# A change to a kernel

A Trainium2 kernel in raw Bass. Each change is traced through the code before it is run; then its result is given, and at the end why.

## The inputs

From the reference program:

~~~python
D_MODEL = 1024
BATCH = 1
SEQ = 512
DEPTH = 1
MIX_WIDTH = D_MODEL
DA_HEADS = 4
DA_QK_DIM = 64
DA_V_DIM = 2 * DA_QK_DIM
DA_WIDTH = DA_HEADS * DA_V_DIM
RET_HEADS = 4
RET_QK_DIM = 64
RET_V_DIM = 2 * RET_QK_DIM
RET_WIDTH = RET_HEADS * RET_V_DIM
Q_BLOCK = 128
RET_CHUNK = 128
EPS = 1e-6
DA_Q_COLS = DA_HEADS * 2 * DA_QK_DIM
DA_K_COLS = DA_HEADS * 2 * DA_QK_DIM
DA_V_COLS = DA_WIDTH
DA_G_COLS = DA_WIDTH
RET_Q_COLS = RET_HEADS * RET_QK_DIM
RET_K_COLS = RET_HEADS * RET_QK_DIM
RET_V_COLS = RET_WIDTH
RET_G_COLS = RET_WIDTH
IN_WIDTH = DA_Q_COLS + DA_K_COLS + DA_V_COLS + DA_G_COLS + RET_Q_COLS + RET_K_COLS + RET_V_COLS + RET_G_COLS
CONV_WIDTH = D_MODEL
CONV_K = 3
N_Q_HEADS = 16
N_KV_HEADS = 4
HEAD_DIM = 64
ATTN_WIDTH = N_Q_HEADS * HEAD_DIM
KV_WIDTH = N_KV_HEADS * HEAD_DIM
WINDOW = 128
BLOCK = 128
N_BRANCHES = 2
NEG_INF = -1e30
IN_COLS = sum(IN_SIZES)
SPLIT_POINTS = tuple(int(c) for c in np.cumsum(IN_SIZES)[:-1])
_drawn_inputs = setup_inputs
def setup_inputs(seed=0):
    out = dict(first_inputs(seed))
    for name, value in second_inputs(seed + 1).items():
        if name != "x":
            out[name + "_2"] = value
    return out
def setup_inputs(seed=0):
    import zlib
    import numpy as np
    out = dict(_drawn_inputs(seed))
    spreads = {}
    factors = {'norm_w': 3.102,
     'q_norm_w': 8.0,
     'k_norm_w': 8.0,
     'lambda_q1': 64.0,
     'lambda_q2': 3.71,
     'lambda_k2': 5.695,
     'subln_w': 8.0,
     'q_norm_g_2': 39.417,
     'k_norm_g_2': 33.595,
     'sinks_2': 64.0,
     'gate_b_2': 64.0,
     'norm_g_2': 3.589}
    for name, (base, spread) in spreads.items():
        noise = np.random.default_rng([zlib.crc32(name.encode()), seed]).standard_normal(out[name].shape)
        drawn = base * np.exp(spread * noise) if base else spread * noise
        out[name] = __import__('jax').numpy.asarray(drawn.astype(out[name].dtype))
    for name, factor in factors.items():
        out[name] = (out[name] * factor).astype(out[name].dtype)
    return out
~~~

## The kernel

This version passes the check below. Parts that the changes do not touch are left out, as marked.

~~~python
from contextlib import ExitStack
import concourse.bass as bass
from concourse import mybir
F32 = mybir.dt.float32
F32R = mybir.dt.float32r
I32 = mybir.dt.int32
ALU = mybir.AluOpType
ACT = mybir.ActivationFunctionType
AXX = mybir.AxisListType.X
P = 128
S = 512
ST = S // P
D = 1024
KC = D // P
EPS = 1e-6
LAMBDA_INIT = 0.8 - 0.6
HD = 64
QK_SCALE = HD ** -0.5
DA_HEADS = 4
RET_HEADS = 4
KV_HEADS = 4
GROUP = 4
TAB = (2 * ST - 1) * P
CENTRE = (ST - 1) * P
BIG = 1e30
R_GATE = 3 * KC
R_KW = R_GATE + 2 * KC
ROWS = R_KW + 5
SLOTS = 4
SPLIT_AHEAD = 3
RSQRT_SEED = 0x5F3759DF
NAT, TRA = "natural", "transposed"
(U_K, U_Q, U_V, U_RQK, U_RV, U_GA, U_GR, U_O0, U_O1, U_KV, U_Q20, U_Q21, U_Z0, U_Z1) = range(14)
U_CONV = 14
U_AOUT = U_CONV + KC
U_COUT = U_AOUT + KC // 4
UNITS = U_COUT + KC // 4
GATES = 4 * UNITS
(A11, A12, A22, S1, S2, S3, S4) = range(7)
LEFT = [(0, 0, 0), (0, 4, 0), (0, 4, 256), (1, 4, 256), (1, 0, 0), (1, 0, 256), (1, 4, 0)]
ORIGINAL = {A11: (0, 0), A12: (1, 0), S4: (1, 1)}
SUM = {S1: 0, S2: 1, S3: 2, A22: 3}
GATE_ORDER = [A11, A12, S2, S1, S4, S3, A22]
GROUPS = 3
PAIRS = KC // 2
PRODUCTS = 7 * PAIRS
FINAL = GATES + PRODUCTS
PIECES = FINAL + 2 * len(LEFT)
RING = 2 * SLOTS
EARLY = 2
BANK_OF = [0, 2, 1, 3, 0, 1, 2]
ADDS = [1, 1, 1, 0, 4, 3, 1]
COMBINED = {A11: 0, A12: 1, S2: 2, S1: 3, S4: 4, S3: 6, A22: 7}
LEAD = 5
SX_AT = [(1, 1), (0, 0), (0, 1), (1, 0)]
ROUNDED_BY_ACT = GATES + EARLY + SLOTS
ROUND_AT = {n: max(n - GATES - LEAD, (n - ROUNDED_BY_ACT) // 2 + 1) for n in range(ROUNDED_BY_ACT, PIECES)}
LOW_BY_DMA = []
ROUNDED_AT = {n: [n + SPLIT_AHEAD] for n in range(GATES - SPLIT_AHEAD)}
ROUNDED_AT.update({GATES - 3: [GATES, GATES + 1], GATES - 2: [GATES + 2], GATES - 1: [GATES + 3], GATES: [GATES + 4, GATES + 5]})
COPY_AT = [*range(4 * U_GA, 4 * U_O0), *range(4 * U_Z0, 4 * U_Z1)]
SUM_AT = [4 * U_Z1 + 4 + 3 * i for i in range(4 * GROUPS)]
def lows_split(n):
    return sum(m not in LOW_BY_DMA for m in range(n + 1))
def slot_of(n):
    if n < GATES:
        return n % SLOTS
    return RING + n - GATES if n < GATES + EARLY else (n - GATES - EARLY) % RING
def landings(n):
    return sum((2 if GATES <= m < FINAL else 1) * (slot_of(m) == slot_of(n)) for m in range(n + 1))
def added(product, s, i=0):
    return 2 * sum(ADDS[:product]) + s * ADDS[product] + i + 1
CV, CB, CC, CZ, Q2, K2, Z2, G2 = 0, 1024, 2048, 3072, 4096, 5120, 5632, 6656
# ... lines 74 to 88 left out
UNIT = [unit_columns(u) for u in range(UNITS)]
NATURAL_BEFORE = [sum(UNIT[v][0] == NAT for v in range(u)) for u in range(UNITS)]
DA_STEPS = DA_HEADS * ST
WIN_STEPS = ST * KV_HEADS
DA_FIRST = 4 * U_RQK
RET_FIRST = DA_STEPS + 6
RET_NORMS = (RET_FIRST + 3, RET_FIRST + 5, RET_FIRST + 9, RET_FIRST + 11)
WIN_FIRST = 4 * U_Z0 + 5
XS_HOOKS = (7, 7, 8, 9)
XD_HOOKS = (10, 11, 12, 13, 14, 15, 16, 18)
TURNS = [("KT", U_Q, 0, 3), ("QT", U_V, 0, 4), ("KT2", U_Q20, 0, 3), ("QT2", U_Q21, 0, 3), ("QT2", U_Z0, 4, 4)]
# ... lines 100 to 125 left out
    for kind, unit, first, later in TURNS:
# ... lines 127 to 184 left out
def tiles_wait(n, half):
    k, phase = divmod(2 * (n - WIN_FIRST) + half, 3)
    return half == 1 and 0 <= k < WIN_STEPS + 2 and phase in (0, 1)
def splits_wait(n, half):
    k, phase = divmod(2 * (n - WIN_FIRST) + half, 3)
    return half == 1 and 0 <= k < WIN_STEPS + 2 and phase == 2
STEPS = {(n, half): steps_after(n, half) for n in range(PIECES) for half in range(2)}
BANK_T_USERS = ("KT", "QT", "TW", "F", "KT2", "QT2", "TP")
T_USE = {}
# ... lines 194 to 198 left out
def tiles_done(n, half):
    u, q = divmod(n, 4)
    if n >= GATES:
        return []
    if UNIT[u][0] == TRA:
        return [(u, q)] if half == 1 else []
    return [(u, 2 * half), (u, 2 * half + 1)] if q == 3 else []
def build(nc, a):
    with ExitStack() as ctx:
        def sb(name, shape, dt=F32, stack=ctx):
            return stack.enter_context(nc.sbuf_tensor(name, shape, dt))
        def sem(name):
            return ctx.enter_context(nc.semaphore(name))
# ... lines 212 to 292 left out
        x1 = sb("x1", [P, ST, D], stack=two)
# ... lines 294 to 354 left out
        v_sum = spare[:, 0:2, 256:512]
        def quarter(t, row, col):
            return t[:, 4 * col:4 * col + 4, row * 256:row * 256 + 256]
        BANK_ORDER = (0, 2, 1, 3)
        def left_of(hi, lo, s_hi, s_lo, product):
            source, chunk, token = LEFT[product]
            return [t[:, chunk:chunk + 4, token:token + 256] for t in ((hi, lo), (s_hi, s_lo))[source]]
        def pair_of(t, c, r):
            return t[:].rearrange("p (h k) s -> p k h s", h=2)[:, c, :, r * 256:r * 256 + 256]
        def w_block(group, row, col):
            w, c = (("w_in_2", G2), ("w_in_2", G2 + D), ("w_out_2", 0))[group]
            return a[w][0, 512 * row:512 * row + 512, c + 512 * col:c + 512 * col + 512]
        def right_of(group, product):
            if product in ORIGINAL:
                return w_block(group, *ORIGINAL[product])
            return w_sums[4 * group + SUM[product]]
        def ring(n):
            slot = slot_of(n)
            raw, hi, lo = ((w_raw, w_hi, w_lo), (w_raw2, w_hi2, w_lo2), (w_raw3, w_hi3, w_lo3))[slot // SLOTS]
            return [t[:, slot % SLOTS, :] for t in (raw, hi, lo)]
        def ring_parts(n, i):
            t = ring(n)[i]
            if n >= FINAL:
                return [t.rearrange("p (k c) -> p k c", k=2)]
            return [t[:, 512 * g:512 * g + 512].rearrange("p (k c) -> p k c", k=4) for g in range(2)]
        def sources(n):
            if n >= FINAL:
                product, h = divmod(n - FINAL, 2)
                return [right_of(2, product)[256 * h:256 * h + 256, :].rearrange("(k p) c -> p k c", p=P)]
            c, i = divmod(n - GATES, 7)
            return [right_of(g, GATE_ORDER[i])[:, c * P:(c + 1) * P].rearrange("(k p) c -> p k c", p=P) for g in range(2)]
        def wait_room(eng, n):
            if n >= GATES + EARLY + RING:
                eng.wait_ge(piece_done, n - RING + 1)
            elif n >= ROUNDED_BY_ACT:
                eng.wait_ge(piece_done, GATES)
            elif n >= GATES + EARLY:
                eng.wait_ge(piece_done, n - EARLY - SLOTS + 1)
            elif n >= GATES:
                eng.wait_ge(piece_done, 4 * U_COUT)
            elif n >= SLOTS:
                eng.wait_ge(piece_done, n - SLOTS + 1)
        def q2(h):
            if h < 8:
                return q2_stack[:, h, :].rearrange("p (s q) -> p s q", s=ST)
            return (yc_hi if h < 12 else yc_lo)[:, 2:2 + ST, (h % 4) * P:(h % 4 + 1) * P]
        def halves(c):
            return (slice(0, HD), slice(HD, P))[::1 - 2 * c]
        def two_keys(block):
            return score[:].rearrange("p b (h k) -> p h b k", h=2)[:, :, :, block * P:(block + 1) * P]
        def own_scores(rows_):
            return rows_.rearrange("p (h b) k -> p h b k", h=2)
        stage2 = prob2[:].rearrange("p a b s -> p (a b s)").rearrange("p (t s) -> p t s", t=4)
        proj = ctx.enter_context(nc.psum_tensor("proj", [P, SLOTS, S], F32))
        score = ctx.enter_context(nc.psum_tensor("score", [P, 2, S], F32))
        bank_t = ctx.enter_context(nc.psum_tensor("bank_t", [P, S], F32))
        bank_o = ctx.enter_context(nc.psum_tensor("bank_o", [P, S], F32))
        def o2_heads(rows_, odd):
            return bank_o[rows_, :].rearrange("p (c odd q) -> p c odd q", c=2, odd=2)[:, :, odd, :]
# ... lines 414 to 420 left out
        w_split = sem("w_split")
        piece_done = sem("piece_done")
        natural_done = sem("natural_done")
        evacuated = [sem(f"evacuated{b}") for b in range(SLOTS)]
# ... lines 425 to 453 left out
        rec2_done = sem("rec2_done")
        v2_hi_done = sem("v2_hi_done"); pT_done = sem("pT_done"); pT_hi_done = sem("pT_hi_done"); pT_split = sem("pT_split")
        av2_done = sem("av2_done")
        o2_low = sem("o2_low")
        o2_summed = sem("o2_summed")
        o2_gated = sem("o2_gated")
        o2_split = sem("o2_split"); yc_done = sem("yc_done"); merged = sem("merged")
        cv_zero = sem("cv_zero")
        act_chain = sem("act_chain"); dve_chain = sem("dve_chain"); pool_chain = sem("pool_chain")
        w_copied = sem("w_copied"); w_gathered = [sem(f"w_gathered{i}") for i in range(GROUPS)]
        minus_done = sem("minus_done"); low_landed = [sem(f"low_landed{i}") for i in range(len(LOW_BY_DMA))]
        sx_summed = sem("sx_summed"); sx_hi_done = sem("sx_hi_done"); sx_split = sem("sx_split")
        u_copied = sem("u_copied"); combined = sem("combined")
        logits_done = sem("logits_done"); gated = sem("gated"); m_hi_done = sem("m_hi_done")
        s_summed = sem("s_summed"); s_hi_done = sem("s_hi_done"); s_split = sem("s_split")
        first_tile = sem("first_tile"); p1_copied = sem("p1_copied"); x_added = sem("x_added")
        out_written = sem("out_written")
        sums_of_w = nc.dram_tensor("w_sums", [512, 4 * GROUPS * 512], F32, kind="Internal").ap()
        w_sums = [sums_of_w[:, 512 * i:512 * i + 512] for i in range(4 * GROUPS)]
        def wait_tile(eng, u, j):
            if UNIT[u][0] == NAT and j < 3:
                eng.wait_ge(natural_done, 3 * NATURAL_BEFORE[u] + j + 1)
            else:
                eng.wait_ge(piece_done, 4 * u + j + 1)
        def wait_evacuated(eng, u, j):
            eng.wait_ge(evacuated[j], u + 1)
        def wait_block(eng, product, s):
            if s == 0:
                eng.wait_ge(first_tile, product + 1)
            else:
                eng.wait_ge(piece_done, FINAL + 2 * product + 2)
        def bank(u, j):
            return proj[:, j, :]
        turn_banks = [bank_t, bank_o]
        xt_banks = [score[:, 0, :], score[:, 1, :], bank_o[:], bank_t[:]]
        xd_banks = xt_banks[0:3]
        block_banks = [[score[:, 0, :], score[:, 1, :]], [proj[:, 0, :], proj[:, 1, :]], [bank_t[:], bank_o[:]], [proj[:, 2, :], proj[:, 3, :]]]
        gate_banks = [block_banks[b][s].rearrange("p (g s) -> p g s", g=2) for b in BANK_ORDER for s in range(2)]
        N_PARAMS = 18
        block = ctx.enter_context(nc.Block())
        @block.sync
        def _(sp):
            def load_piece(n):
                u, q = divmod(n, 4)
                raw, landed = ring(n)[0], raw_landed[slot_of(n)]
                if n >= GATES:
                    for dst, src in zip(ring_parts(n, 0), sources(n)):
                        sp.dma_start(dst, src).then_inc(landed, 16)
                    return
                kind, cols = UNIT[u]
                if kind == NAT:
                    w, c = cols[0]
                    src = a[w][0, 256 * q:256 * q + 256, c:c + 512].rearrange("(k p) c -> p k c", p=P)
                    dst = raw.rearrange("p (k c) -> p k c", k=2)
                else:
                    w, c = cols[q]
                    src = a[w][0, :, c:c + P].rearrange("(k p) c -> p k c", p=P)
                    dst = raw.rearrange("p (k c) -> p k c", k=KC)
                sp.dma_start(dst, src).then_inc(landed, 16)
            for i in range(4):
                cols_i = slice(256 * i, 256 * i + 256)
                sp.dma_start(x_in[:, :, cols_i], a["x"][0, :, cols_i].rearrange("(s p) c -> p s c", p=P)).then_inc(x_landed[i], 16)
                load_piece(i)
            def load_parameters():
                sp.dma_start(rows[0:R_GATE, :], a["conv_w_2"][0].rearrange("k (t p) -> (k t) p", p=P)).then_inc(params, 16)
                sp.dma_start(rows[R_GATE:R_KW, :], a["gate_b_2"].rearrange("o (t p) -> (o t) p", p=P)).then_inc(params, 16)
                for i, w in enumerate(("k_norm_w", "q_norm_w", "k_norm_g_2", "q_norm_g_2")):
                    for h in range(2):
                        sp.dma_start(rows[R_KW + i:R_KW + i + 1, h * HD:(h + 1) * HD], a[w]).then_inc(params, 16)
                sp.dma_start(rows[ROWS - 1:ROWS, :], a["subln_w"]).then_inc(params, 16)
                for i, w in enumerate(("lambda_q1", "lambda_q2", "lambda_k1", "lambda_k2")):
                    sp.dma_start(lam_v[:, i, :], a[w][0, :].partition_broadcast(P)).then_inc(params, 16)
                for i, w in enumerate(("ret_decay_fwd", "ret_decay_bwd")):
                    sp.dma_start(dec[:, 4 * i:4 * i + 4], a[w][0, :].partition_broadcast(P)).then_inc(params, 16)
                sp.dma_start(sink[:], a["sinks_2"][0, :].partition_broadcast(P)).then_inc(params, 16)
            load_parameters()
            def copy_block(i):
                t, group = divmod(i, GROUPS)
                sp.dma_start(w_sums[4 * group + t], w_block(group, *((0, 0), (1, 1), (1, 1), (1, 0))[t])).then_inc(w_copied, 16)
            for n in range(SLOTS, PIECES):
                if n == GATES:
                    for group in range(2):
                        sp.wait_ge(w_gathered[group], 16 * 4)
                if n == FINAL:
                    sp.wait_ge(w_gathered[2], 16 * 4)
                wait_room(sp, n)
                load_piece(n)
                if n in COPY_AT:
                    copy_block(COPY_AT.index(n))
            for row, col, product, i in ((0, 0, A12, 0), (1, 1, S3, 1), (1, 0, S3, 2), (0, 1, S4, 0)):
                for s in range(2):
                    sp.wait_ge(x_added, added(product, s, i))
                    t = 2 * row + s
                    sp.dma_start(a["out"][0, t * P:(t + 1) * P, col * 512:(col + 1) * 512],
                                 x1[:, t, col * 512:(col + 1) * 512]).then_inc(out_written, 16)
            sp.wait_ge(out_written, 16 * 2 * ST)
        @block.gpsimd
        def _(pool):
            pool.memset(ident[:], 0.0).then_inc(pool_chain, 1)
            pool.wait_ge(pool_chain, 1)
            pool.affine_select(out=ident[:], in_=ident[:], compare_op=ALU.not_equal, fill=1.0, base=0,
                               pattern=[[-1, P]], channel_multiplier=1).then_inc(setup, 1)
            pool.iota(table[:, 0, :].bitcast(I32), pattern=[[1, TAB]], base=-CENTRE, channel_multiplier=-1).then_inc(setup, 1)
            def prepare_mask():
                pool.wait_ge(piece_done, 4 * U_KV)
                pool.memset(mask[:], 0.0).then_inc(pool_chain, 1)
                pool.wait_ge(pool_chain, 2)
                pool.affine_select(out=mask[:], in_=mask[:], compare_op=ALU.is_ge, fill=BIG, base=P,
                                   pattern=[[-1, 2 * P]], channel_multiplier=1).then_inc(pool_chain, 1)
                pool.wait_ge(pool_chain, 3)
                pool.affine_select(out=mask[:], in_=mask[:], compare_op=ALU.is_ge, fill=BIG, base=-1,
                                   pattern=[[1, 2 * P]], channel_multiplier=-1).then_inc(setup_mask, 1)
            def round_piece(n):
                raw, hi, _ = ring(n)
                pool.wait_ge(raw_landed[slot_of(n)], 16 * landings(n))
                wait_room(pool, n)
                pool.tensor_scalar(hi, raw, 1.0, 1.0, ALU.mult, ALU.mult).then_inc(hi_done, 1)
            def part_keys(m):
# ... lines 572 to 575 left out
                if m:
                    pool.wait_ge(av2_done, m)
                for c, (op, base, pattern, step) in enumerate(blocks):
                    pool.affine_select(out=pT_hi[:, c, :, :], in_=pT[:, 0, :, :], compare_op=op, fill=0.0,
                                       base=base, pattern=pattern, channel_multiplier=step)
                pool.wait_ge(pT_done, m + 1)
                for c, (op, base, pattern, step) in enumerate(blocks):
                    last = pool.affine_select(out=pT_lo[:, c, :, :], in_=pT[:, 1, :, :], compare_op=op, fill=0.0,
                                              base=base, pattern=pattern, channel_multiplier=step)
                last.then_inc(pT_split, 1)
            def gather(i):
                group, step = divmod(i, 4)
                t = (0, 2, 1, 3)[step]
                if i == 0:
                    pool.wait_ge(w_copied, 16 * 4 * GROUPS)
                if step >= 2:
                    pool.wait_ge(w_gathered[group], 16 * step)
                source = (w_block(group, 0, 1), w_sums[4 * group], w_block(group, 0, 1), w_sums[4 * group + 1])[t]
                pool.dma_start(w_sums[4 * group + t], source, accum_op=ALU.add).then_inc(w_gathered[group], 16)
            def gather_low(n):
                i = LOW_BY_DMA.index(n)
                pool.wait_ge(minus_done, i + 1)
                for part_of_low, source in zip(ring_parts(n, 2), sources(n)):
                    pool.dma_start(part_of_low, source, accum_op=ALU.add).then_inc(low_landed[i], 16)
# ... lines 600 to 618 left out
        def _(act):
# ... lines 620 to 622 left out
            def done(ins):
                chain[0] += 1
                ins.then_inc(act_chain, 1)
                act.wait_ge(act_chain, chain[0])
            def take_xt(m):
                b, c = divmod(m, KC)
                act.wait_ge(xt_done, m + 1)
                if m == KC + 4:
                    act.wait_ge(ssq_done, 3 * ST)
                act.activation(x_raw[b][0][:, c, :], xt_banks[c % 4], ACT.Copy, scale=norm_cols[:, m:m + 1]).then_inc(xt_hi_done, 1)
            def row_squares(s):
                for i in range(4):
                    act.wait_ge(x_landed[i], 16)
                act.activation(sq_x[:, s, :], x_in[:, s, :], ACT.Square, accum_out=ssq[:, s:s + 1]).then_inc(ssq_done, 1)
# ... lines 637 to 642 left out
            def square(dst, src, buffers=1):
                if squares[0] >= buffers:
                    act.wait_ge(sq_used, squares[0] - buffers + 1)
                act.activation(dst, src, ACT.Square).then_inc(sq_done, 1)
                squares[0] += 1
            def distance_table(h):
                act.activation(table[:, h % 2, :], diff[:], ACT.Abs, scale=2.0 ** (-8.0 * (h + 1) / DA_HEADS)).then_inc(distance_done, 1)
            def round_block(n):
                raw, hi, _ = ring(n)
                act.wait_ge(raw_landed[slot_of(n)], 16 * landings(n))
                wait_room(act, n)
                act.activation(hi, raw, ACT.Copy).then_inc(block_hi_done, 1)
                if n in LOW_BY_DMA:
                    act.wait_ge(block_hi_done, n - ROUNDED_BY_ACT + 1)
                    act.activation(ring(n)[2], hi.bitcast(F32), ACT.Copy, scale=-1.0).then_inc(minus_done, 1)
            def take_first(c):
                act.wait_ge(yc_done, KC)
                if c:
                    act.wait_ge(combined, 7 * (c - 1) + COMBINED[S2])
                act.wait_ge(piece_done, GATES + 7 * c + 1)
                act.activation(u_sum, gate_banks[7 * c % 8], ACT.Copy).then_inc(u_copied, 1)
            def take_tanh(c, r):
                act.wait_ge(combined, 7 * c + COMBINED[(S4, A22)[r]])
                for h in range(2):
                    for g in range(2):
                        t = KC * g + c + 4 * h
                        x = logit[:, r, h, g, :]
                        last = act.activation(x, x, ACT.Tanh, bias=half_b[:, t:t + 1], scale=0.5 - h)
                last.then_inc(logits_done, 1)
            def round_merged(c, r):
                act.wait_ge(gated, 6 * c + 3 * r + 3)
                act.activation(pair_of(m_hi, c, r)[:, r:2, :], pair_of(part, c, r)[:, r:2, :], ACT.Copy).then_inc(m_hi_done, 1)
            def gate_step(x):
# ... lines 676 to 690 left out
                if x == PRODUCTS + 1:
                    act.wait_ge(piece_done, FINAL)
                if PRODUCTS + 1 <= x < PRODUCTS + 3:
                    for k in (2 * (x - PRODUCTS - 1), 2 * (x - PRODUCTS - 1) + 1):
# ... lines 695 to 698 left out
            def take_low(m):
                act.wait_ge(av2_done, m + 1)
                if m:
                    act.wait_ge(o2_gated, m)
                for odd in range(2):
                    act.activation(o2_sum[odd * HD:(odd + 1) * HD, :, :], o2_heads(slice(HD, P), odd), ACT.Copy).then_inc(o2_low, 1)
            def take_retention(m):
                act.wait_ge(rt_done, m + 1)
                if m == 6:
                    act.wait_ge(av_done, DA_STEPS)
                dst = rkT[:, m, :] if m < 2 else q_decT[:, m - 2, :] if m < 6 else rqT[:, m - 6, :]
                act.activation(dst, score[:, m % 2, :], ACT.Copy).then_inc(rt_free, 1)
            for n in range(PIECES):
                for half in range(2):
# ... lines 713 to 779 left out
                    if n == FINAL + 2 * A11 + 1:
                        wait_block(act, A11, half)
                        act.wait_ge(combined, 7 * PAIRS)
                        act.activation((th2, acc)[half][:], block_banks[0][half], ACT.Copy).then_inc(p1_copied, 1)
                    if n >= GATES and half == 1:
                        gate_step(n - GATES)
# ... lines 786 to 793 left out
                    for kind, m in STEPS[(n, half)]:
# ... lines 795 to 862 left out
                        elif kind == "QT2":
                            act.wait_ge(t_done, T_USE[(kind, m)] + 1)
                            for c in range(2):
                                here, _ = halves(c)
                                act.activation(q2(2 * m + c)[here, :, :], bank_t[here, :].rearrange("p (s q) -> p s q", s=ST),
                                               ACT.Copy, scale=q2ws[here, :]).then_inc(qk2_hi_done, 1)
                        elif kind == "S2":
                            if m >= KV_HEADS:
                                act.wait_ge(scores2, m + 1)
# ... lines 872 to 891 left out
                            act.activation(pT[:, 0, :, :], bank_t[:].rearrange("p (r x) -> p r x", r=GROUP), ACT.Copy).then_inc(pT_hi_done, 1)
                    if (n, half) == (4 * U_V, 0):
                        act.wait_ge(diff_done, 1)
                        act.wait_ge(rs_turned, 1)
                        distance_table(0)
                        distance_table(1)
                    if (n, half) == (4 * U_RQK + 1, 0):
                        act.wait_ge(decay_arg, 1)
                        act.activation(ret_c[:], ret_c[:], ACT.Exp).then_inc(decay_done, 1)
                    if (n, half) == (4 * U_RQK + 2 + RET_HEADS, 0):
                        act.wait_ge(decay_arg, 1 + RET_HEADS)
                        act.activation(dmat[:], dmat[:], ACT.Exp).then_inc(decay_done, 1)
                    if (n, half) == (4 * U_GR + 3, 1):
                        act.wait_ge(scores_done, DA_STEPS)
                        act.dma_start(x1[:], a["x"][0].rearrange("(t p) d -> p t d", p=P)).then_inc(x_again, 16)
        @block.vector
        def _(dve):
            chain = [0]
            def done(ins):
                chain[0] += 1
                ins.then_inc(dve_chain, 1)
                dve.wait_ge(dve_chain, chain[0])
            def rsqrt(n, width):
                v, y, t = rs_v[:, 0:n], rs_y[:, 0:n], rs_t[:, 0:n]
                done(dve.tensor_scalar(v, v, 1.0 / width, EPS, ALU.mult, ALU.add))
                done(dve.tensor_scalar(t.bitcast(I32), v.bitcast(I32), 1, None, ALU.logical_shift_right))
                done(dve.tensor_scalar(y.bitcast(I32), t.bitcast(I32), -1.0, float(RSQRT_SEED), ALU.mult, ALU.add))
                for _ in range(3):
                    done(dve.scalar_tensor_tensor(out=t, in0=y, scalar=-0.5, in1=y, op0=ALU.mult, op1=ALU.mult))
                    done(dve.tensor_tensor(t, t, v, ALU.mult))
                    done(dve.scalar_tensor_tensor(out=y, in0=t, scalar=1.5, in1=y, op0=ALU.add, op1=ALU.mult))
            def take_xt_low(m):
                b, c = divmod(m, KC)
                dve.wait_ge(xt_hi_done, m + 1)
                dve.scalar_tensor_tensor(out=x_raw[b][1][:, c, :], in0=xt_banks[c % 4], scalar=norm_cols[:, m:m + 1],
                                         in1=x_raw[b][0][:, c, :].bitcast(F32), op0=ALU.mult, op1=ALU.subtract).then_inc(xt_split, 1)
            def split_piece(n):
                if n < ROUNDED_BY_ACT:
                    dve.wait_ge(hi_done, n + 1)
                else:
                    dve.wait_ge(block_hi_done, n - ROUNDED_BY_ACT + 1)
                raw, hi, lo = ring(n)
                dve.tensor_tensor(lo, raw, hi.bitcast(F32), ALU.subtract).then_inc(w_split, 1)
# ... lines 935 to 941 left out
            def prepare_columns():
                dve.wait_ge(params, 16 * N_PARAMS)
                dve.wait_ge(rows_turned, 1)
                done(dve.tensor_copy(cols[:], score[:, 0, 0:ROWS]))
                done(dve.tensor_tensor_reduce(lam_j[:], lam_v[:, 0, :], lam_v[:, 2, :], 1.0, 0.0, ALU.mult, ALU.add, lam_s[:, 0:1]))
                dve.tensor_tensor_reduce(lam_j[:], lam_v[:, 1, :], lam_v[:, 3, :], 1.0, 0.0, ALU.mult, ALU.add,
                                         lam_s[:, 1:2]).then_inc(lam_sum, 1)
                dve.tensor_scalar(qws[:], qw, QK_SCALE, None, ALU.mult).then_inc(weights_ready, 1)
# ... lines 950 to 971 left out
            def prepare_distances():
                dve.wait_ge(setup, 2)
                dve.tensor_copy(diff[:], table[:, 0, :].bitcast(I32)).then_inc(diff_done, 1)
            def prepare_decays():
                dve.wait_ge(diff_done, 1)
                minus_p = diff[:, CENTRE:CENTRE + 1]
                for k, (sign, steps) in enumerate(((-1.0, 1.0), (1.0, P), (1.0, P - 1.0), (-1.0, 0.0))):
                    dve.tensor_scalar(steps_to[:, k:k + 1], minus_p, sign, float(steps), ALU.mult, ALU.add).then_inc(dve_chain, 1)
                    chain[0] += 1
                dve.wait_ge(dve_chain, chain[0])
                for k in range(4):
                    dve.tensor_scalar(ret_c[:, k, :], log_g[:, 4 * (k % 2):4 * (k % 2) + 4], steps_to[:, k:k + 1], None, ALU.mult)
                dve.tensor_scalar(ret_c[:, 4:6, :], log_g[:].rearrange("p (c h) -> p c h", c=2), float(P), None, ALU.mult).then_inc(decay_arg, 1)
            def prepare_matrix(h):
                near = diff[:, CENTRE:CENTRE + P]
                done(dve.tensor_scalar(dmat[:, h, :], near, neg_log_b[:, h:h + 1], None, ALU.mult))
                dve.scalar_tensor_tensor(out=dmat[:, h, :], in0=near, scalar=log_g[:, h:h + 1], in1=dmat[:, h, :],
                                         op0=ALU.mult, op1=ALU.min).then_inc(decay_arg, 1)
            sums = [0]
            def head_sums(dst, buf, heads):
                sums[0] += 1
                dve.wait_ge(sq_done, sums[0])
                dve.tensor_reduce(dst, buf.rearrange("p (h d) -> p h d", h=heads), AXX, ALU.add).then_inc(sq_used, 1)
            tanhs = [KC]
            def split_convolved(t):
                done(dve.tensor_copy(yc_hi[:, t, :], acc[:]))
                dve.tensor_tensor(yc_lo[:, t, :], acc[:], yc_hi[:, t, :].bitcast(F32), ALU.subtract).then_inc(yc_done, 1)
# ... lines 999 to 1072 left out
            def input_sums(q):
                x = [[[quarter(t, row, col).bitcast(F32) for t in (xt_hi, xt_lo)] for col in range(2)] for row in range(2)]
                s1, s2, s4, s3 = (quarter(sx, *at) for at in SX_AT)
                def add(out, one, other, op):
                    dve.tensor_tensor(out, one, other, op).then_inc(sx_summed, 1)
                    sx_count[0] += 1
                    dve.wait_ge(sx_summed, sx_count[0])
                def minus(out, one, other):
                    dve.scalar_tensor_tensor(out=out, in0=one, scalar=-1.0, in1=other, op0=ALU.mult, op1=ALU.subtract).then_inc(sx_summed, 1)
                    sx_count[0] += 1
                    dve.wait_ge(sx_summed, sx_count[0])
                if q == 0:
                    dve.wait_ge(piece_done, 4 * U_COUT)
                    add(s1, x[1][1][0], x[1][0][0], ALU.subtract)
                    add(s1, s1, x[1][1][1], ALU.add)
# ... lines 1088 to 1100 left out
            def input_low(q):
                dve.wait_ge(sx_hi_done, q + 1)
                dve.tensor_tensor(quarter(sx_lo, *SX_AT[q]), quarter(sx, *SX_AT[q]), quarter(sx_hi, *SX_AT[q]).bitcast(F32),
                                  ALU.subtract).then_inc(sx_split, 1)
            def combine(c, product):
# ... lines 1106 to 1108 left out
                first, second = ([logit[:, r, h, :, :] for h in range(2)] for r in range(2))
                dve.wait_ge(piece_done, n + 1)
                if product == A12:
                    dve.wait_ge(u_copied, c + 1)
# ... lines 1113 to 1116 left out
                if product == A12:
                    dve.tensor_tensor(first[0], u_sum, psum, ALU.add).then_inc(combined, 1)
                elif product == S2:
                    dve.tensor_tensor(w_sum, u_sum, psum, ALU.add).then_inc(combined, 1)
                elif product == S1:
                    dve.tensor_tensor(v_sum, w_sum, psum, ALU.add).then_inc(combined, 1)
                elif product == S4:
                    dve.tensor_tensor(first[1], v_sum, psum, ALU.add).then_inc(combined, 1)
                elif product == S3:
                    if c:
# ... lines 1127 to 1131 left out
            def gate(c, r):
                ta, tb = (logit[:, r, :, g, :] for g in range(2))
                merged_here = pair_of(part, c, r)
                dve.wait_ge(logits_done, 2 * c + r + 1)
                dve.scalar_tensor_tensor(out=merged_here, in0=ta, scalar=1.0, in1=merged_here, op0=ALU.add, op1=ALU.mult).then_inc(gated, 1)
                dve.scalar_tensor_tensor(out=tb, in0=tb, scalar=1.0, in1=pair_of(y_b, c, r), op0=ALU.add, op1=ALU.mult).then_inc(gated, 1)
                dve.wait_ge(gated, 6 * c + 3 * r + 2)
                dve.tensor_tensor(merged_here, tb, merged_here, ALU.add).then_inc(gated, 1)
            def merged_low(c, r):
                dve.wait_ge(m_hi_done, 2 * c + r + 1)
                hi, lo, raw = (pair_of(t, c, r)[:, r:2, :] for t in (m_hi, m_lo, part))
                dve.tensor_tensor(lo, raw, hi.bitcast(F32), ALU.subtract).then_inc(merged, 1)
# ... lines 1144 to 1163 left out
            def left_sums(c):
                m11, m21, m12, m22 = (part[:, t, r * 256:r * 256 + 256] for t in (c, c + 4) for r in range(2))
                dve.wait_ge(merged, 2 * c + 2)
                done(dve.tensor_tensor(m22, m22, m21, ALU.subtract))
                done(dve.tensor_tensor(m21, m11, m21, ALU.subtract))
                done(dve.scalar_tensor_tensor(out=m11, in0=m22, scalar=-1.0, in1=m11, op0=ALU.mult, op1=ALU.subtract))
                dve.scalar_tensor_tensor(out=m12, in0=m12, scalar=-1.0, in1=m11, op0=ALU.mult, op1=ALU.subtract).then_inc(s_summed, 1)
            def left_lows(c):
                for i, t in enumerate((c, c + 4)):
                    dve.wait_ge(s_hi_done, 2 * c + i + 1)
                    last = dve.tensor_tensor(s_lo[:, t, :], part[:, t, :], s_hi[:, t, :].bitcast(F32), ALU.subtract)
                last.then_inc(s_split, 1)
            def add_blocks(product, s):
                x11, x12, x21, x22 = (x1[:, 2 * row + s, col * 512:(col + 1) * 512] for row in range(2) for col in range(2))
                first, second, third, fourth = (banks[s] for banks in block_banks)
                p2 = p3 = third
                p4 = p7 = second
                p5, p6 = fourth, first
                w, v = (th2, acc)[s][:], logit[:, s, 0, :, :].rearrange("p g c -> p (g c)")
                def add(i, out, one, other, op=ALU.add):
                    if added(product, s, i) > 1:
                        dve.wait_ge(x_added, added(product, s, i) - 1)
                    dve.tensor_tensor(out, one, other, op).then_inc(x_added, 1)
                if product != S1:
                    wait_block(dve, product, s)
                if product == A11:
                    dve.wait_ge(p1_copied, s + 1)
                    add(0, x11, x11, w)
                elif product == A12:
                    add(0, x11, x11, p2)
                elif product == A22:
                    add(0, x21, x21, p4)
                elif product == S2:
                    add(0, w, w, p6)
                    add(1, v, w, p5)
                    add(2, x12, x12, v, ALU.subtract)
                    add(3, x21, x21, w)
                elif product == S3:
                    add(0, x22, x22, v, ALU.subtract)
                    add(1, x22, x22, p7, ALU.subtract)
                    add(2, x21, x21, p7)
                elif product == S4:
                    add(0, x12, x12, p3, ALU.subtract)
            def take_steps(n, half):
                for kind, m in STEPS[(n, half)]:
                    if kind == "XT":
                        take_xt_low(m)
                    elif kind == "RS_X":
                        dve.wait_ge(ssq_done, ST + 2 * ST * m)
                        if m == 0:
                            done(dve.tensor_copy(rs_v[:, 0:ST], ssq[:]))
                        else:
                            done(dve.tensor_tensor(rs_v[:, 0:ST], ssq_half[:, :, 0], ssq_half[:, :, 1], ALU.add))
                        rsqrt(ST, D)
                        if m == 0:
                            dve.tensor_scalar(rs_k[:], rs_y[:, 0:ST], QK_SCALE, None, ALU.mult)
                        dve.tensor_copy(rs_x[:, m, :], rs_y[:, 0:ST]).then_inc(rs_done, 1)
                        if m == 0:
                            dve.memset(ones, 1.0)
# ... lines 1223 to 1388 left out
                    elif kind == "AG":
# ... lines 1390 to 1392 left out
                        for odd in range(2):
                            r = slice(odd * HD, (odd + 1) * HD)
                            dve.wait_ge(o2_low, 2 * m + odd + 1)
                            dve.tensor_tensor(o2_sum[r, :, :], o2_heads(slice(0, HD), odd), o2_sum[r, :, :], ALU.add).then_inc(o2_summed, 1)
                        dve.wait_ge(o2_summed, 2 * m + 2)
                        g2 = gT2[:, 2 * j:2 * j + 2, i * P:(i + 1) * P]
# ... lines 1399 to 1441 left out
        def _(pe):
            def wait_low(n):
                if n in LOW_BY_DMA:
                    pe.wait_ge(low_landed[LOW_BY_DMA.index(n)], 16 * len(sources(n)))
                else:
                    pe.wait_ge(w_split, lows_split(n))
            def products(out, left, right, first, last):
                pe.matmul(out, left[0], right[0], start=first, stop=False)
                pe.matmul(out, left[0], right[1], start=False, stop=False)
                return pe.matmul(out, left[1], right[0], start=False, stop=last)
            def transposes(step, sources, outs):
                if step[0] == "TP" and step[1]:
                    pe.wait_ge(pT_done, step[1])
                elif step[0] == "KT":
                    if step[1] >= 2:
                        pe.wait_ge(t_free, T_USE[step] - 1)
                elif T_USE[step]:
                    pe.wait_ge(t_free, T_USE[step])
                for src, dst in zip(sources, outs):
                    last = pe.transpose(dst, src, ident[:])
                last.then_inc(t_done, 1)
            def quarters(t):
                return [t[:, c * P:(c + 1) * P] for c in range(4)]
# ... lines 1465 to 1612 left out
            def keep_busy(count):
                for _ in range(count):
                    pe.transpose(bank(U_K, 3)[:, 0:P], ident[:], ident[:])
# ... lines 1616 to 1623 left out
            for n in range(GATES):
# ... lines 1625 to 1632 left out
                if UNIT[u][0] == NAT:
                    w = [t[:, slot, :].rearrange("p (k c) -> p k c", k=2) for t in (w_hi, w_lo)]
                    order = [(kk, s) for kk in range(2) for s in range(ST)] if q < 3 else [(kk, s) for s in range(ST) for kk in range(2)]
                    if n == 0:
                        order = []
                        for kk in range(2):
                            for l, r in ((0, 0), (1, 0), (0, 1)):
                                if l == r:
                                    pe.wait_ge(hi_done, 1)
                                    pe.wait_ge(xt_hi_done, kk + 1)
                                elif l:
                                    pe.wait_ge(xt_split, kk + 1)
                                else:
                                    pe.wait_ge(w_split, 1)
# ... lines 1647 to 1649 left out
                            if kk:
                                last.then_inc(piece_done, 1)
                            for kind, m in STEPS[(0, kk)]:
                                step(kind, m)
                    for e, (kk, s) in enumerate(order):
                        if q == 0 and kk == 0 and u:
                            pe.wait_ge(evacuated[s], u)
                        if u in (U_K, U_KV) and (s == 0 or q == 3):
                            pe.wait_ge(xt_split, (KC if u == U_KV else 0) + 2 * q + kk + 1)
                        if u == U_O0 and (s == 0 or q == 3):
                            pe.wait_ge(mixed, 2 * q + kk + 1)
                        if e == 0:
                            pe.wait_ge(w_split, n + 1)
# ... lines 1663 to 1665 left out
                        if e == 7:
                            last.then_inc(piece_done, 1)
                        elif q == 3 and kk == 1:
                            last.then_inc(natural_done, 1)
# ... lines 1670 to 1672 left out
                else:
                    w = [t[:, slot, :].rearrange("p (k c) -> p k c", k=KC) for t in (w_hi, w_lo)]
                    right = left
                    if u >= U_AOUT:
                        right = (o2_hi, o2_lo) if u < U_COUT else (yc_hi, yc_lo)
# ... lines 1678 to 1685 left out
                    for k in range(KC):
                        last = products(bank(u, q), [t[:, k, :] for t in w], [t[:, k, :] for t in right], k == 0, k == KC - 1)
                        if k == KC - 1:
                            last.then_inc(piece_done, 1)
                        if k % 4 == 3:
                            for kind, m in STEPS[(n, k // 4)]:
                                step(kind, m)
            def wait_combined(x):
                c, i = divmod(x, 7)
                if i == 0:
                    pe.wait_ge(u_copied, c + 1)
                else:
                    pe.wait_ge(combined, 7 * c + COMBINED[GATE_ORDER[i]])
            for x in range(PRODUCTS):
# ... lines 1700 to 1712 left out
                if x < 7 and LEFT[product][0]:
                    pe.wait_ge(sx_split, 4)
                left = left_of(xt_hi, xt_lo, sx_hi, sx_lo, product)
                for g in range(2):
                    w = [ring_parts(n, i)[g] for i in (1, 2)]
                    for k in range(4):
                        last = products(gate_banks[x % 8][:, g, :], [t[:, k, :] for t in w], [t[:, k, :] for t in left], k == 0, k == 3)
                last.then_inc(piece_done, 1)
            for n in range(FINAL, PIECES):
                product, h = divmod(n - FINAL, 2)
                w = [ring_parts(n, i)[0] for i in (1, 2)]
                left = left_of(m_hi, m_lo, s_hi, s_lo, product)
                wait_low(n)
                for e, (kk, s) in enumerate([(kk, s) for kk in range(2) for s in range(2)] if h == 0 else [(kk, s) for s in range(2) for kk in range(2)]):
                    k = 2 * h + kk
                    if product in (A11, A12, A22) and s == 0:
                        pe.wait_ge(merged, 2 * k + 1 + int(product == A22))
                    if product == S1 and s == 0:
                        pe.wait_ge(s_split, k + 1)
                    if k == 0:
                        if product <= S1:
                            wait_combined(PRODUCTS - 8 + ((BANK_ORDER.index(BANK_OF[product]) * 2 + s) - PRODUCTS) % 8)
                        elif product == S2:
                            pe.wait_ge(p1_copied, s + 1)
                        else:
                            pe.wait_ge(x_added, added(A22 if product == S3 else A12, s))
                    last = products(block_banks[BANK_OF[product]][s], [t[:, k, s * P:(s + 1) * P] for t in left],
                                    [t[:, kk, :] for t in w], k == 0, k == 3)
                    if e == 3:
                        last.then_inc(piece_done, 1)
                    elif h == 1 and e == 1:
                        last.then_inc(first_tile, 1)
_INS = ["x", "norm_w", "w_in", "q_norm_w", "k_norm_w", "lambda_q1", "lambda_k1", "lambda_q2", "lambda_k2", "subln_w",
        "ret_decay_fwd", "ret_decay_bwd", "w_out", "norm_g_2", "w_in_2", "conv_w_2", "q_norm_g_2", "k_norm_g_2",
        "sinks_2", "w_conv_out_2", "w_attn_out_2", "gate_b_2", "w_out_2"]
def kernel(**inputs):
    import numpy as _np
    import concourse.bacc as _bacc
    from concourse import mybir as _mybir
    from concourse.bass_utils import run_bass_kernel_spmd as _run
    nc = _bacc.Bacc("TRN2", target_bir_lowering=False, num_devices=1)
    arrays, args = {}, {}
    for name in _INS:
        v = _np.ascontiguousarray(inputs[name])
        arrays[f"in_{name}_dram"] = v
        args[name] = nc.dram_tensor(f"in_{name}_dram", v.shape, _mybir.dt.from_np(v.dtype), kind="ExternalInput").ap()
    args["out"] = nc.dram_tensor("out_0_dram", (1, S, D), _mybir.dt.float32, kind="ExternalOutput").ap()
    build(nc, args)
# ... lines 1761 to 1763 left out
~~~

## The check

Each version is built for the chip and then run in the instruction-level simulator with its race detector on. The run must end, and the outputs must be finite and agree with the reference within bounds. A version can fail by a data race, a semaphore race, a deadlock, NaN or inf, wrong values, a read of memory that it has not written, or a refusal by the build. The simulator fills memory that was never written with NaN and refuses most reads of bytes that still belong to an earlier tile. The race detector takes semaphore waits and drains, with what follows from them, as order. Queue order serves between TensorE's matmuls and transposes, except in the row-tile case below; on another engine it does not order a compute instruction's write after an earlier compute instruction's read, whatever the distance. It also counts as data races, when nothing orders them, two engines on one PSUM bank and 32-partition quadrant, reads included; two matmuls from different row tiles of one tiling mode into one bank and quadrant; and two Pool instructions in which different Q7 cores both read or both write the same 16 partitions, the cores being counted from each operand's start partition. A wait on an engine's compute instruction covers its earlier compute instructions. Most reads of SBUF or PSUM bytes last written under another tensor's name are refused, padding included.

## Change 1, to the kernel above

~~~diff
--- before.py
+++ after.py
@@ -466,6 +466,7 @@
         u_copied = sem("u_copied"); combined = sem("combined")
         logits_done = sem("logits_done"); gated = sem("gated"); m_hi_done = sem("m_hi_done")
         s_summed = sem("s_summed"); s_hi_done = sem("s_hi_done"); s_split = sem("s_split")
+        left_half = sem("left_half")
         first_tile = sem("first_tile"); p1_copied = sem("p1_copied"); x_added = sem("x_added")
         out_written = sem("out_written")
         sums_of_w = nc.dram_tensor("w_sums", [512, 4 * GROUPS * 512], F32, kind="Internal").ap()
@@ -542,11 +543,15 @@
                     copy_block(COPY_AT.index(n))
             for row, col, product, i in ((0, 0, A12, 0), (1, 1, S3, 1), (1, 0, S3, 2), (0, 1, S4, 0)):
                 for s in range(2):
+                    t = 2 * row + s
+                    if (product, s) == (S4, 1):
+                        sp.wait_ge(x_added, added(product, s, 0))
+                        sp.dma_start(a["out"][0, t * P:(t + 1) * P, 512:768], x1[:, t, 512:768]).then_inc(out_written, 16)
+                        break
                     sp.wait_ge(x_added, added(product, s, i))
-                    t = 2 * row + s
                     sp.dma_start(a["out"][0, t * P:(t + 1) * P, col * 512:(col + 1) * 512],
                                  x1[:, t, col * 512:(col + 1) * 512]).then_inc(out_written, 16)
-            sp.wait_ge(out_written, 16 * 2 * ST)
+            sp.wait_ge(out_written, 16 * (2 * ST + 1))
         @block.gpsimd
         def _(pool):
             pool.memset(ident[:], 0.0).then_inc(pool_chain, 1)
@@ -904,6 +909,8 @@
                     if (n, half) == (4 * U_GR + 3, 1):
                         act.wait_ge(scores_done, DA_STEPS)
                         act.dma_start(x1[:], a["x"][0].rearrange("(t p) d -> p t d", p=P)).then_inc(x_again, 16)
+            act.wait_ge(x_added, added(S4, 1, 1))
+            act.dma_start(a["out"][0, P:2 * P, 768:D], x1[:, 1, 768:D]).then_inc(out_written, 16)
         @block.vector
         def _(dve):
             chain = [0]
@@ -1184,7 +1191,7 @@
                     if added(product, s, i) > 1:
                         dve.wait_ge(x_added, added(product, s, i) - 1)
                     dve.tensor_tensor(out, one, other, op).then_inc(x_added, 1)
-                if product != S1:
+                if product != S1 and (product, s) != (S4, 1):
                     wait_block(dve, product, s)
                 if product == A11:
                     dve.wait_ge(p1_copied, s + 1)
@@ -1202,8 +1209,13 @@
                     add(0, x22, x22, v, ALU.subtract)
                     add(1, x22, x22, p7, ALU.subtract)
                     add(2, x21, x21, p7)
-                elif product == S4:
+                elif s == 0:
                     add(0, x12, x12, p3, ALU.subtract)
+                else:
+                    dve.wait_ge(left_half, 1)
+                    add(0, x12[:, 0:256], x12[:, 0:256], p3[:, 0:256], ALU.subtract)
+                    wait_block(dve, product, s)
+                    add(1, x12[:, 256:512], x12[:, 256:512], p3[:, 256:512], ALU.subtract)
             def take_steps(n, half):
                 for kind, m in STEPS[(n, half)]:
                     if kind == "XT":
@@ -1736,12 +1748,25 @@
                             pe.wait_ge(p1_copied, s + 1)
                         else:
                             pe.wait_ge(x_added, added(A22 if product == S3 else A12, s))
+                    if (product, s) == (S4, 1):
+                        continue
                     last = products(block_banks[BANK_OF[product]][s], [t[:, k, s * P:(s + 1) * P] for t in left],
                                     [t[:, kk, :] for t in w], k == 0, k == 3)
                     if e == 3:
                         last.then_inc(piece_done, 1)
                     elif h == 1 and e == 1:
                         last.then_inc(first_tile, 1)
+                if product == S4:
+                    for columns in (slice(0, 256), slice(256, 512)):
+                        for kk in range(2):
+                            k = 2 * h + kk
+                            if k == 0:
+                                pe.wait_ge(x_added, added(A12, 1))
+                            last = products(block_banks[BANK_OF[product]][1][:, columns], [t[:, k, P:2 * P] for t in left],
+                                            [t[:, kk, columns] for t in w], k == 0, k == 3)
+                        if h == 1 and columns.start == 0:
+                            last.then_inc(left_half, 1)
+                    last.then_inc(piece_done, 1)
 _INS = ["x", "norm_w", "w_in", "q_norm_w", "k_norm_w", "lambda_q1", "lambda_k1", "lambda_q2", "lambda_k2", "subln_w",
         "ret_decay_fwd", "ret_decay_bwd", "w_out", "norm_g_2", "w_in_2", "conv_w_2", "q_norm_g_2", "k_norm_g_2",
         "sinks_2", "w_conv_out_2", "w_attn_out_2", "gate_b_2", "w_out_2"]
~~~

### Trace

1. The diff, hunk by hunk.
 - Semaphores: `left_half = sem("left_half")` is new.
 - SP tail: for (S4, 1) the store covers only columns 512:768 of row tile 1, then `break`. The final wait becomes `16 * (2 * ST + 1)`.
 - ACT tail: a wait on `x_added` for `added(S4, 1, 1)`, then a DMA of columns 768:1024 of row tile 1, incrementing `out_written`.
 - DVE `add_blocks`: (S4, 1) skips the opening `wait_block`. It waits on `left_half`, adds columns 0:256 of `p3`, waits for the block, then adds columns 256:512.
 - PE final loop: the (S4, 1) products leave the `e` loop by `continue`. They are issued after it in two column halves, with `left_half` and `piece_done` increments. The bank is `block_banks[BANK_OF[S4]][1]`.

2. Constants. S4 is 6, and `BANK_OF[6]` is 2, so `block_banks[2]` is `[bank_t[:], bank_o[:]]`. For s = 1 the bank is `bank_o`, [P, 512] F32, which is 2 KiB per partition and exactly one PSUM bank. On the DVE side `third = block_banks[2][1]`, and `p3 = third`, so the reader names the same bank. Both column halves lie in that one bank, over all four quadrants.

3. Do the `x_added` counts still agree? `ADDS = [1, 1, 1, 0, 4, 3, 1]`, so the sum before S4 is 10 and `added(S4, s, i) = 20 + s + i + 1`. S4 with s = 0 raises the count to 21. For s = 1, i = 0 it reaches 22, and i = 1 gives 23. Inside `add`, i = 0 first waits for 21 and i = 1 for 22. SP's `added(S4, 1, 0)` is 22, the left half, and ACT's 23 is the right half. S4 is last, so no later product needs a larger `ADDS` entry. The counts hold.

4. Is `out_written` reached, and can a wait on it be met early? SP issues six stores for the first three tuples, then one for (S4, 0) and one half for (S4, 1), which makes eight. ACT issues one. Nine times 16 is 144, and `16 * (2 * 4 + 1)` is 144. The only wait asks for the full total, so increments from two queues cannot satisfy it early. The `break` leaves only the inner loop of the last tuple. The row tile is t = 1, rows P:2P, matching ACT's `x1[:, 1, 768:D]`. Closed.

5. Are PE's increments preserved? For n = FINAL + 12, h = 0, the order is (0,0), (0,1), (1,0), (1,1). The s = 1 entries, e = 1 and e = 3, are skipped after their waits, so the old `piece_done` increment at e = 3 goes with them. The new block's final `last.then_inc(piece_done, 1)` replaces it. For n = FINAL + 13, h = 1, the order is (0,0), (1,0), (0,1), (1,1). Entry e = 1 has s = 0 and still increments `first_tile`; e = 3 is skipped and replaced likewise. `left_half` is incremented once, in h = 1 after columns 0:256, on the kk = 1 product's third matmul. One instruction does not carry both increments, since `piece_done` follows the second column half. DVE's `wait_block(dve, S4, 1)` asks for FINAL + 14 = PIECES, which is reached. No cycle appears: PE waits only for `added(A12, 1)` = 4 before this tile, long since due.

6. Are the new operands legal? The moving slices are `t[:, kk, columns]` of the [P, 2, 512] ring view, 256 columns wide, inside the bytes already rounded and split for this piece. The stationary slice is `t[:, k, P:2 * P]`, the same as s = 1 before. The output is 256 F32 columns of one bank. DVE's adds have one PSUM input, `p3`, and one SBUF input. Nothing here is refused.

7. Does accumulation survive two halves of one bank that stay open across h = 0 and h = 1? With h = 0 the matmuls are:
 - columns 0:256, k = 0: the first has `start=True`; k = 1 then adds.
 - columns 256:512, k = 0: the first has `start=True` again; k = 1 then adds.
 The Trainium skill's page on PSUM states that such a first matmul clears the written bits of the whole 2 KiB bank over the quadrants written, not only of its own columns. So the second `start=True` clears the bits of columns 0:256 while their sum of k = 0 and 1 lies there. With h = 1 the product for columns 0:256, k = 2, has `start=False`. Its first matmul finds clear bits and overwrites. The left half ends as the k = 2, 3 contribution alone. Columns 256:512 keep all four. On a chip `x12` row tile 1, columns 0:256, then subtracts a half sum: finite but wrong output in columns 512:768 of rows 128:256.

8. Is DVE's early read ordered against PE's remaining writes? In h = 1 PE issues columns 0:256 (six matmuls), the last with `then_inc(left_half, 1)`, then six more for columns 256:512 into `bank_o`. DVE runs `dve.wait_ge(left_half, 1)`, then, with `x_added` at 21, `dve.tensor_tensor` reading `p3[:, 0:256]`. What can hold that read past the six later matmuls? The 21 comes from DVE's own add for (S4, 0), which waits on `first_tile` at 7, raised at e = 1 of h = 1, before either half. `wait_block(dve, product, s)` comes only after the early add. In the other direction, PE waits on nothing from DVE between the halves: the `x_added` wait stands only under `k == 0`, which is h = 0. So the TensorE writes to columns 256:512 and the VectorE read of columns 0:256 share a bank and all four quadrants with no order between them. The columns being disjoint does not help: the PSUM page says the collision goes by bank and quadrant, whichever bytes are touched, and the check counts it.

9. Remaining places. The right-half add comes after `piece_done` = PIECES, so it follows every PE write. The SP store of columns 512:768 and the second add's write of 768:1024 in `x1` are disjoint bytes. ACT's DMA waits for 23, which covers the last add. The lines that call `add_blocks` for S4 are left out, but no position of the call could delay PE's second half or add a wait between `left_half` and the read that the printed code lacks.

10. Weighing. Two faults stand. The unordered PE write against the DVE read in `bank_o` (step 8) needs no particular schedule for a detector that goes by waits, and it is met while the kernel runs. The lost partial sum (step 7) is certain in value. The forecast is that the race detector reports a PSUM bank conflict on `bank_o` first, with wrong values standing behind it.

Verdict before the run: it fails with a data race (chance of passing: 2 in 100).

### Result

The version deadlocked.

~~~text
DeadlockException: Deadlock detected!
simulate(): machine quiescent with 5 timeline(s) still parked — deadlock:
  Core 0: DVE waits for PE, PE waits for DVE.
  Core 0: DVE is stuck at I-4257 (EventSemaphore, just before kernel.py:1193): left_half (Sem214) is 0 and must be >= 1. PE I-9094 (Matmult, kernel.py:1463) would add 1, but comes 30 instructions after I-9060, where PE is stuck.
  Core 0: PE is stuck at I-9060 (EventSemaphore, just before kernel.py:1461): w_split (Sem122) is 144 and must be >= 145. DVE I-4263 (TensorTensor, kernel.py:941) would add 1, but comes 4 instructions after I-4257, where DVE is stuck; 1 more instruction would add to it.
  Core 0: SP is stuck at I-410 (DMACopy, kernel.py:552): x_added (Sem217) is 7 and must be >= 16. DVE I-4258 (TensorTensor, kernel.py:1193) would add 1, but comes 1 instruction after I-4257, where DVE is stuck; 18 more instructions would add to it.
  Core 0: ACT is stuck at I-2115 (DMACopy, kernel.py:913): x_added (Sem217) is 7 and must be >= 23. DVE I-4258 (TensorTensor, kernel.py:1193) would add 1, but comes 1 instruction after I-4257, where DVE is stuck; 18 more instructions would add to it.
  Core 0: PL is stuck at I-9115 (EventSemaphore, just after kernel.py:575): barrier_Pool_Activation_PE_DVE_SP_gather (Sem96) is 0 and must be >= 4. ACT I-9106 (Drain, just after kernel.py:913) would add 1, but comes 2 instructions after I-2115, where ACT is stuck; 3 more instructions would add to it.
~~~

## Trying a fix

DVE waits at I-4257 for `left_half`, whose PE increment comes 30 instructions after I-9060; there PE needs `w_split` 145, due from DVE I-4263. The change turned `elif product == S4` into `elif s == 0` and `else`, which also catch S1, formerly no branch. After A11, A12 and A22 `x_added` is 6; S1 with s = 0 subtracts `p3` and makes it 7, and s = 1 waits for S4's half. SP and ACT wait for later adds; PL waits in the barrier. Both branches must name S4. Steps 7 and 8 remain real behind it: the halves need separate banks. The right half takes `block_banks[0][1]`, last read by the first S2 add with s = 1, so PE must wait for count 11.

~~~diff
--- before.py
+++ after.py
@@ -1210,11 +1210,11 @@
                     add(1, x22, x22, p7, ALU.subtract)
                     add(2, x21, x21, p7)
-                elif s == 0:
+                elif product == S4 and s == 0:
                     add(0, x12, x12, p3, ALU.subtract)
-                else:
+                elif product == S4:
                     dve.wait_ge(left_half, 1)
                     add(0, x12[:, 0:256], x12[:, 0:256], p3[:, 0:256], ALU.subtract)
                     wait_block(dve, product, s)
-                    add(1, x12[:, 256:512], x12[:, 256:512], p3[:, 256:512], ALU.subtract)
+                    add(1, x12[:, 256:512], x12[:, 256:512], first[:, 256:512], ALU.subtract)
             def take_steps(n, half):
                 for kind, m in STEPS[(n, half)]:
@@ -1758,10 +1758,10 @@
                         last.then_inc(first_tile, 1)
                 if product == S4:
-                    for columns in (slice(0, 256), slice(256, 512)):
+                    for columns, used, free_at in ((slice(0, 256), BANK_OF[S4], added(A12, 1)), (slice(256, 512), BANK_OF[S2], added(S2, 1))):
                         for kk in range(2):
                             k = 2 * h + kk
                             if k == 0:
-                                pe.wait_ge(x_added, added(A12, 1))
-                            last = products(block_banks[BANK_OF[product]][1][:, columns], [t[:, k, P:2 * P] for t in left],
+                                pe.wait_ge(x_added, free_at)
+                            last = products(block_banks[used][1][:, columns], [t[:, k, P:2 * P] for t in left],
                                             [t[:, kk, columns] for t in w], k == 0, k == 3)
                         if h == 1 and columns.start == 0:
~~~

S1 again adds nothing, so the counts run to 23 and DVE reaches the split for 145. Each half now accumulates in its own bank, and the early read of `bank_o` meets PE writes only in `score[:, 1, :]`. The new risk is the PE wait for 11: it is met if the left-out DVE loop places the S2 adds, which need only products before S4, ahead of anything that needs S4. That is likely. Chance of passing: 88 in 100.

The patched version passed the check.

The run confirms the cure: S1 adds nothing again, and the halves use separate banks; it was not run on a chip. It also bears out the forecast's guess at the left-out DVE loop, since PE's new wait for 11 is met. That wait is needed before bank 0 is reused, and nothing of the change is given up. Guards and bank move passed together, so the run does not show that each was needed.

## Why change 1 failed

A wait whose increment depends on a later instruction of the waiting queue never ends; this follows from the code and the message. In the passing kernel `elif product == S4` kept S1 out, in line with `ADDS[S1]` = 0. A chip would hang too: the Trainium skill's page on hangs names unsatisfiable semaphore waits as a cause. For the halves the rule is the PSUM page's: written bits are cleared, and collisions counted, by bank and quadrant.

The trace in hindsight. Step 3 went wrong: "The counts hold." It computed `added` for S4 from `ADDS` and never asked which products reach `elif s == 0:` and `else:`. The guard `if product != S1 and (product, s) != (S4, 1):` shows that S1 is expected here, and no printed branch names it. Three stray S1 adds would leave 23, not 20, before S4, so step 9's claim that ACT's wait for 23 "covers the last add" is false too.

Step 1 omitted the changed `elif`. Step 5's "No cycle appears" is false, its increments for S4 and step 4's 144 are never reached, and step 8's `x_added` of 21 and step 10's ranking fail likewise. Step 5's claim that PE "waits only for `added(A12, 1)` = 4 before this tile" is false too: `wait_low(n)` first makes PE wait for `w_split`, which DVE raises, and that is where PE stopped.

The faults of steps 7 and 8 are real by the code and the PSUM page, but no run showed them: PE stopped before S4's matmuls. The patched version has neither: it reads the right half from `first[:, 256:512]`, which for s = 1 is `score[:, 1, :]`, while the left half stays in `bank_o`.

To carry over. When an `elif` that names a case becomes a test on another variable or a bare `else`, list every value that reaches it, including those that used to match no branch, and check what each now waits for.
